# A change to a kernel

A Trainium2 kernel in raw Bass. Each change is traced through the code before it is run; then its result is given, and at the end why.

## The inputs

From the reference program:

~~~python
D_MODEL = 2048
BATCH = 1
SEQ = 256
DEPTH = 1
DEC_BATCH = 8
DEC_SEQ = 4
PAST_LEN = 256
PAGE_SIZE = 128
HEAD_DIM = 128
N_HEADS = D_MODEL // HEAD_DIM
H_A = N_HEADS // 2
H_M = N_HEADS - H_A
W_A = H_A * HEAD_DIM
W_M = H_M * HEAD_DIM
MIX_WIDTH = W_A + W_M
QK_M = 2 * W_M
N_IN = 3 * W_A + H_A + QK_M + 2 * W_M + 2 * H_M
D_FF = 128 * ((8 * D_MODEL // 3 + 127) // 128)
CONV_W = 4
MLSTM_CHUNK = 64
Q_BLOCK = 128
EPS = 1e-6
ATTN_SCALE = HEAD_DIM ** -0.5
kernel_name = 'fox_mlstm_parallel_heads_macaron_step'
~~~

The reference program's inputs, by name, type and shape:

~~~text
x_prompt: float32 [1, 256, 2048]
x_sample: float32 [8, 4, 2048]
cache_k: float32 [1, 20, 128, 8, 128]
cache_v: float32 [1, 20, 128, 8, 128]
cache_logf: float32 [1, 20, 128, 8]
state_conv: float32 [1, 8, 3, 2048]
state_C: float32 [1, 8, 8, 128, 128]
state_n: float32 [1, 8, 8, 128]
state_m: float32 [1, 8, 8]
page_table: int32 [8, 2]
g_ffn1: float32 [1, 2048]
w1_gate: float32 [1, 2048, 5504]
w1_up: float32 [1, 2048, 5504]
w1_down: float32 [1, 5504, 2048]
g_mix: float32 [1, 2048]
w_in: float32 [1, 2048, 7192]
b_fox_f: float32 [1, 8]
b_m_i: float32 [1, 8]
b_m_f: float32 [1, 8]
conv_w: float32 [1, 4, 2048]
conv_b: float32 [1, 2048]
g_q: float32 [1, 128]
g_k: float32 [1, 128]
g_out_a: float32 [1, 8, 128]
g_out_m: float32 [1, 8, 128]
w_out: float32 [1, 2048, 2048]
g_ffn2: float32 [1, 2048]
w2_gate: float32 [1, 2048, 5504]
w2_up: float32 [1, 2048, 5504]
w2_down: float32 [1, 5504, 2048]
~~~

## The kernel

This version passes the check below. Parts that the changes do not touch are left out, as marked.

~~~python
from contextlib import ExitStack
import concourse.bass as bass
from concourse import mybir
from concourse.alu_op_type import AluOpType as ALU
F32 = mybir.dt.float32
F32R = mybir.dt.float32r
I32 = mybir.dt.int32
ACT = mybir.ActivationFunctionType
AX = mybir.AxisListType
P = 128
D = 2048
KD = D // P
TP = 256
NB = 8
TS = 4
SM = NB * TS
T = TP + SM
H = 8
HD = 128
NPG = 2
CHUNK = 23
# ... lines 22 to 27 left out
COL_F_A = 3 * H * HD
COL_M = COL_F_A + H
# ... lines 30 to 35 stand in the diff
EXTW = EXT + NB * EXTS
TT = [(0, P), (1, P), (2, SM)]
class Group:
    def __init__(self, turn, index, nk, real, tiles):
        self.turn, self.index, self.real, self.tiles = turn, index, real, tiles
        self.turns = nk // SLOTS
        self.width = P * len(tiles)
def plan():
    turn, index, out = 0, 0, {}
# ... lines 45 to 53 left out
    for n, part in ((0, swiglu), (0, mixer), (1, ending)):
# ... lines 55 to 59 left out
def build(nc, A, O):
# ... lines 61 to 63 left out
    def sem(name):
        if name not in sems:
            sems[name] = ctx.enter_context(nc.semaphore(name))
        return sems[name]
    def area(side):
        scope = ExitStack()
        return scope, lambda name, shape, dt=F32: scope.enter_context(nc.sbuf_tensor(name, shape, dt, side=side))
# ... lines 71 to 78 left out
    ident, ones = t_("ident", [P, P]), t_("ones", [P, P])
# ... lines 80 to 98 left out
    pages_sb = t_("pages_sb", [1, NB * NPG], I32)
# ... lines 100 to 111 left out
    ps = ctx.enter_context(nc.psum_tensor("ps", [P, NBANK, 512], F32))
    V_FFN, V_MIX, V_CB, V_CW, V_GQ, V_GK, V_GA, V_GM = (0, 32), 16, 48, 64, 128, 129, 130, 138
    scope, l_ = area("left")
    with scope:
        x_rows, vec_rows = l_("x_rows", [P, 3, D]), l_("vec_rows", [P, 2, P])
        g1_rows, lower = l_("g1_rows", [KD, P]), l_("lower", [P, P])
# ... lines 118 to 141 left out
    def swiglu_memory(n):
        scope, l_ = area("left")
        with scope:
            if n == 1:
                l_("x1_offset", [P, 16])
            x = x0 if n == 0 else (l_("x1_hi", [P, KD, T], F32R), l_("x1_lo", [P, KD, T], F32R))
# ... lines 148 to 156 stand in the diff
        n0_rows, m0 = m_("n0_rows", [NB * H, HD]), m_("m0", [H, NB])
        scope, l_ = area("left")
        with scope:
# ... lines 160 to 164 left out
            page = l_("page", [P, 3, H * HD])
# ... lines 166 to 168 left out
            kpT = l_("kpT", [P, 2, H * HD])
            lf_past = l_("lf_past", [P, NB * NPG, H])
            qz = l_("qz", [P, NPG, NB * SM])
            nl_past = xt[:, :, :].rearrange("p r t -> p (r t)")[:, 0:NPG * NB * SM].rearrange("p (c n) -> p c n", c=NPG)
# ... lines 173 to 180 left out
            pz, out_rows = kpT[:, 0, :].rearrange("p (r n) -> p r n", r=4), kpT[:, 1, 0:2 * HD]
            flat = [x[:, :, :].rearrange("p h t -> p (h t)") for x in (qa, ka)]
# ... lines 183 to 188 stand in the diff
        with scope:
# ... lines 190 to 200 left out
            n_new = l_("n_new", [P, 1 + NB, H])
# ... lines 202 to 217 left out
    scope, l_ = area("left")
# ... lines 219 to 221 left out
    w_loaded = [sem(f"w_loaded{s}") for s in range(SLOTS)]
# ... lines 223 to 225 left out
    out_stored = sem("out_stored")
# ... lines 227 to 231 left out
        return next(g.width for g in (OUT_M, OUT_B, OUT_A) if turn >= g.turn - OUT_A.turn)
# ... lines 233 to 238 left out
    def v_loaded(p):
# ... lines 240 to 246 stand in the diff
        return ((), (1, 2), (4,), (6,))[t] if t < 4 else (2 * t,)
# ... lines 248 to 261 left out
    wg, wu, wd = ([tiles_of(A[f"w{n}_{kind}"]) for n in (1, 2)] for kind in ("gate", "up", "down"))
    wi, wo = tiles_of(A["w_in"]), tiles_of(A["w_out"])
    @block.sync
    def _(sp):
        def load_turn(turn, slots, parts, fresh=False):
            for s in slots:
                if not fresh:
                    sp.wait_ge(w_hi_ready, turn * SLOTS + (s + 1 - SLOTS))
                    sp.wait_ge(w_lo_ready, turn * SLOTS + (s + 1 - SLOTS))
                for c, src in parts(s):
                    sp.dma_start(w_raw[:, s, c:c + src.shape[-1]], src).then_inc(w_loaded[s], 32 // len(parts(s)))
        def load_group(g, turn, unit_src, start=0):
# ... lines 274 to 305 left out
        for half in range(2):
            c = slice(half * D // 2, (half + 1) * D // 2)
            sp.dma_start(x_rows[:, 1, c], A["x_prompt"][0, P:2 * P, c]).then_inc(sem(f"x_loaded{half}"), 16)
# ... lines 309 to 311 left out
        def load_mixer(name, count, w, col, meanwhile=None, before_last=None):
# ... lines 313 to 319 left out
            if meanwhile:
                load_turn(g.turn, range(SLOTS), columns(w, col, g.width))
                meanwhile()
                for s in range(SLOTS):
                    sp.wait_ge(sem("sample_pv"), 3 + s + 1)
# ... lines 325 to 328 left out
        def load_state(h):
            sp.dma_start(C_ring[h % 4], A["state_C"][0, :, h, :, :].rearrange("b d e -> d b e")).then_inc(
                sem(f"C_loaded{h % 4}"), 16)
        def load_out():
            a, b, m = OUT_A, OUT_B, OUT_M
            load_turn(a.turn, range(SLOTS), columns(wo, 0, a.width))
            sp.wait_ge(w_used, O_MOST)
            load_state(0)
            load_turn(a.turn + 1, range(2), lambda s: columns(wo, 0, a.width)(SLOTS + s))
            state_traffic()
            load_turn(a.turn + 1, range(2, SLOTS), lambda s: columns(wo, 0, a.width)(SLOTS + s))
            with sp.Fori(0, 2) as i:
                for kt in range(b.turns):
                    load_turn(i * b.turns + (b.turn + kt), range(SLOTS),
                              lambda s: columns(wo, i * b.width + a.width, b.width)(kt * SLOTS + s))
            with sp.Fori(0, 2) as i:
# ... lines 345 to 382 stand in the diff
                    sp.wait_ge(sem("sample_pv"), p - VRING + 1)
                values(p)
        def state_traffic():
            def free_state(h):
                sp.wait_ge(sem(f"C_stored{h % 4}"), 16 * (h // 4 + 1))
            sp.wait_ge(banks_free, NBANK + G_O * NBANK)
            load_state(1)
            sp.wait_ge(w_hi_ready, OUT_A.turn * SLOTS + SLOTS)
            sp.wait_ge(w_lo_ready, OUT_A.turn * SLOTS + SLOTS)
            load_state(2)
            load_state(3)
            for h in range(H):
                sp.wait_ge(sem("C_new"), h + 1)
                sp.dma_start(O["C_sample"][0, :, h, :, :].rearrange("b d e -> d b e"), C_ring[h % 4]).then_inc(
                    sem(f"C_stored{h % 4}"), 16)
                sp.wait_ge(sem("Cp_ready"), h + 1)
                sp.dma_start(O["C_prompt"][0, 0, h, :, :], Cp[:, h % 2, :]).then_inc(sem(f"Cp_stored{h % 2}"), 16)
# ... lines 400 to 409 left out
        for u in (9, 11):
            sp.wait_ge(sem("y_rows_ready_v"), u // 2 + 1)
            sp.dma_start(*y_part(u % 3, 3, 4)).then_inc(sem("y_stored"), 16)
    SUM_QK, SUM_Y, SUM_M = 0, 16, 24
    @block.gpsimd
    def _(pool):
        nc.gpsimd.memset(ones[:, :], 1.0).then_inc(pool_const, 1)
        nc.gpsimd.memset(ident[:, :], 0.0).then_inc(pool_const, 1)
# ... lines 418 to 438 left out
        def small(dst, src):
            pool.dma_start(dst, src).then_inc(small_loaded, 16)
# ... lines 441 to 445 left out
        small(vec_rows[1:2, 1, :], A["g_k"])
        small(vec_rows[2:10, 1, :], A["g_out_a"][0])
        small(vec_rows[10:18, 1, :], A["g_out_m"][0])
        wi_p = A["w_in"][0].rearrange("(k p) n -> p k n", p=P)
# ... lines 450 to 452 left out
        for c, name in enumerate(("b_fox_f", "b_m_f", "b_m_i")):
            small(b_gates[:, c * H:(c + 1) * H], A[name].to_broadcast([P, H]))
        small(pages_sb[:, :], A["page_table"].rearrange("b n -> (b n)").unsqueeze(0))
# ... lines 456 to 461 stand in the diff
            pool.dma_start(lf_past[:, p, :], A["cache_logf"][0][bass.ds(pid, 1), :, :]
# ... lines 463 to 472 left out
        for q in range(4):
            pool.dma_start(conv0_rows[q * SM:q * SM + 3 * NB, :].rearrange("r (c p) -> r c p", c=4),
                           A["state_conv"][0].rearrange("b r (c q p) -> (b r) c q p", q=4, p=P)[:, :, q, :]).then_inc(
                               sem("state_loaded"), 16)
        pool.dma_start(n0_rows[:, :], A["state_n"][0].rearrange("b h d -> (b h) d")).then_inc(sem("state_loaded"), 16)
        pool.dma_start(m0[:, :], A["state_m"][0].rearrange("b h -> h b")).then_inc(sem("state_loaded"), 16)
# ... lines 479 to 486 left out
        for i in range(2):
            half = slice(16 * i, 16 * (i + 1))
# ... lines 489 to 516 left out
        pool.wait_ge(out_stored, 16 * (6 + 4 + 2 + 6))
# ... lines 518 to 527 left out
    def _(act):
        def split_hi(turn, slot, width):
            act.wait_ge(w_loaded[slot], turn * 32 + 32)
            if not (isinstance(turn, int) and turn == 0):
                act.wait_ge(w_used, turn * 2 + (slot // 2 + 1))
            nc.scalar.copy(w_hi[:, slot, 0:width], w_raw[:, slot, 0:width]).then_inc(w_hi_ready, 1)
        def split_turns(g, turn, n, after):
            with act.Fori(1, n) as kt:
                for s in range(SLOTS):
                    split_hi(turn + kt, s, g.width)
            split_pair(turn + n, 0, after)
        def split_pair(turn, s, width):
            split_hi(turn, s, width)
            split_hi(turn, s + 1, width)
# ... lines 542 to 551 left out
        def ya_operand_hi(h):
            act.wait_ge(sem("ya_scaled"), 1 + h + 1)
            nc.scalar.copy(ya_hi[:, h, :], ya[:, h, :]).then_inc(sem("xn_hi"), 1)
        def ym_operand_hi(h):
            act.wait_ge(sem("ym_scaled"), h + 1)
            nc.scalar.copy(ym_hi[:, h, :], vm[:, h, :]).then_inc(sem("xn_hi"), 1)
# ... lines 558 to 566 left out
        def x_square(i, t):
            x_final(act, i, t)
            if t >= 3:
                act.wait_ge(sem("x_added"), (KD - 1) * i + t - 2)
            elif i >= 1:
                act.wait_ge(sem("x_added"), (KD - 1) * i)
# ... lines 573 to 596 left out
        def last_half(i, g, after):
            turn0 = g.turn + g.turns
# ... lines 599 to 607 left out
        def swiglu(n):
            gate = mem[n]["gate"]
            for part in "cab":
                g = groups[f"gu{n}{part}"]
                t0 = TILE0[f"gu{n}{part}"]
                def silus(i):
                    for j in range(len(g.tiles) // 2):
                        act.wait_ge(sem("gate_scaled"), i * 4 + (t0 + j + 1))
                        nc.scalar.activation(gate[:, j, :], gate[:, j, :], ACT.Silu).then_inc(sem("silu_ready"), 1)
# ... lines 617 to 622 left out
                with act.Fori(0, NGRP[part]) as i:
                    turn0 = i * g.turns + g.turn
# ... lines 625 to 635 left out
        act.dma_start(g1_rows[:, :], A["g_ffn1"].rearrange("l (r p) -> (l r) p", p=P)).then_inc(sem("g1_loaded"), 16)
        for half in range(2):
            c = slice(half * D // 2, (half + 1) * D // 2)
            act.dma_start(x_rows[:, 0, c], A["x_prompt"][0, 0:P, c]).then_inc(sem(f"x_loaded{half}"), 16)
            act.dma_start(x_rows[0:SM, 2, c], A["x_sample"].rearrange("b t d -> (b t) d")[:, c]).then_inc(
                sem(f"x_loaded{half}"), 16)
# ... lines 642 to 656 left out
        def natural_copy(dst, bank, i, made, name):
            t, half, n = i // 2, i % 2, TT[i // 2][1]
            act.wait_ge(sem(made), i + 1)
            nc.scalar.copy(dst[0:n, t, half * 512:half * 512 + 512], ps[0:n, bank, :]).then_inc(sem(name), 1)
        for i in range(1, 4):
            turn0 = g.turn + i * g.turns
            for kt in range(g.turns):
# ... lines 664 to 670 stand in the diff
                    head_square(3)
                if i == 2 and kt == 1:
# ... lines 673 to 703 left out
        def pt_copy(h):
            act.wait_ge(sem("pt_done"), h + 1)
# ... lines 706 to 725 stand in the diff
        act.wait_ge(sem("sample_max"), 1)
        for g2 in range(2):
            for k, (c0, src) in enumerate(((0, ps[:, 6, g2 * 256:(g2 + 1) * 256]), (256, ps[:, 1, 384 + g2 * SM:384 + (g2 + 1) * SM]))):
                nc.scalar.activation(Ps[:, g2, c0:c0 + src.shape[-1]], src, ACT.Exp, bias=nmx[:, 0, g2:g2 + 1],
                                     accum_out=den[:, k, g2:g2 + 1]).then_inc(sem("sample_exp"), 1)
        act.wait_ge(sem("sample_pT"), 1)
        nc.scalar.copy(PTs[:, :], ps[:, 0, :]).then_inc(sem("sample_pT_ready"), 1)
        nc.scalar.copy(PTn[:, :], ps[0:SM, 2, 256:512]).then_inc(sem("sample_pT_ready"), 1)
# ... lines 734 to 765 left out
        def conv_rows_copy(b):
            act.wait_ge(sem("conv_rows_done"), b + 1)
            nc.scalar.copy(conv_rows[:, b * 512:(b + 1) * 512], ps[0:27, (7, 4, 5, 6)[b], :]).then_inc(sem("conv_rows_ready"), 1)
        def split_o(step):
            split_pair(IN_O.turn + step // 2, step % 2 * 2, IN_O.width if step < 16 else OUT_A.width)
        for step in range(16):
# ... lines 772 to 791 left out
            if step == 15:
                act.wait_ge(w_used, O_MOST)
                for i in range(2):
                    act.wait_ge(sem("kmsT_done"), i + 1)
                    nc.scalar.copy(kms[:, i * 512:(i + 1) * 512], ps[:, 7 - 2 * i, :]).then_inc(sem("kms_ready"), 1)
# ... lines 797 to 845 left out
        act.wait_ge(out_stored, 12 * 16)
        swiglu(1)
        def y_copy(u):
            act.wait_ge(sem("y_rows_done"), u + 1)
            (t, n), q = TT[u % 3], u // 3
            nc.scalar.copy(y_rows[0:n, t, q * 512:(q + 1) * 512], ps[0:n, 4 + u % 4, :]).then_inc(sem("y_rows_ready"), 1)
        g = groups["down1c"]
        for kt in range(1, 2 * g.turns):
# ... lines 854 to 865 left out
    def _(dve):
# ... lines 867 to 871 left out
        def split_lo(turn, slot, width):
            dve.wait_ge(w_hi_ready, turn * SLOTS + (slot + 1))
            nc.vector.tensor_tensor(w_lo[:, slot, 0:width], w_raw[:, slot, 0:width], w_hi[:, slot, 0:width].bitcast(F32),
                                    ALU.subtract).then_inc(w_lo_ready, 1)
        def split_turns(g, turn, n, after):
            with dve.Fori(1, n) as kt:
# ... lines 878 to 883 stand in the diff
        def rsqrt_mean(i, y, v, tmp, src, width):
# ... lines 885 to 935 left out
        def x_add(i, t):
            dve.wait_ge(sem("x_squared"), KD * i + t + 1)
            if t >= 2:
                dve.wait_ge(sem("x_added"), (KD - 1) * i + t - 1)
            if t >= 1:
                nc.vector.tensor_tensor(x_acc, x_acc, x_sq[t % 2], ALU.add).then_inc(sem("x_added"), 1)
        def first_group(i, g):
# ... lines 943 to 957 left out
            for kt in range(1, g.turns):
# ... lines 959 to 970 left out
                if i >= 1 and kt < 3:
# ... lines 972 to 978 stand in the diff
                nc.vector.tensor_tensor(seq_rows[:, :].rearrange("p (g j t) -> p g j t", g=2, j=4),
# ... lines 980 to 984 left out
        def last_half(i, g, scale, after):
            turn0 = g.turn + g.turns
# ... lines 987 to 1000 left out
        def swiglu(n):
            hid_hi, hid_lo = mem[n]["hid"]
            gate, up = mem[n]["gate"], mem[n]["up"]
            for part in "cab":
                g = groups[f"gu{n}{part}"]
                t0, f0, nj = TILE0[f"gu{n}{part}"], HID0[part], len(g.tiles) // 2
                def scaled(i, turn0):
                    for j in range(nj):
                        wait_bank(dve, g, turn0, i + g.index, 2 * j)
                        nc.vector.tensor_tensor(gate[:, j, :], ps[:, 2 * j, 0:T], rsx[:, :], ALU.mult).then_inc(
                            sem("gate_scaled"), 1)
                        wait_bank(dve, g, turn0, i + g.index, 2 * j + 1)
                        freed = 2 if j < nj - 1 else NBANK - 2 * (nj - 1)
                        nc.vector.tensor_tensor(up[:, j, :], ps[:, 2 * j + 1, 0:T], rsx[:, :], ALU.mult).then_inc(
                            banks_free, freed)
                def hidden(i):
                    dve.wait_ge(banks_free, (i + g.index) * NBANK + 2 * NBANK)
                    for j in range(nj):
                        dve.wait_ge(sem("silu_ready"), i * 4 + (t0 + j + 1))
                        nc.vector.tensor_tensor(up[:, j, :], up[:, j, :], gate[:, j, :], ALU.mult).then_inc(
# ... lines 1021 to 1025 left out
                    for j in range(nj):
                        dve.wait_ge(sem("hid_hi_ready"), i * 4 + (t0 + j + 1))
                        nc.vector.tensor_tensor(hid_lo[:, i * 4 + (f0 + j), :], up[:, j, :],
                                                hid_hi[:, i * 4 + (f0 + j), :].bitcast(F32),
                                                ALU.subtract).then_inc(sem("hid_ready"), 1)
                    dve.wait_ge(sem("hid_ready"), i * 4 + (t0 + nj))
                if part == "c":
                    first_group(2 * n, g)
                    split_pair(g.turn + g.turns, 0, UW)
# ... lines 1035 to 1056 stand in the diff
                residual(d, 0, 0.5)
                split_pair(d.turn + d.turns, 2, groups["down1c"].width)
        def residual(g, half, scale):
            for b in range(NBANK):
                wait_bank(dve, g, half * g.turns + g.turn, half + g.index, b)
                x = X[:, half * NBANK + b, :]
# ... lines 1063 to 1072 left out
        nc.vector.tensor_tensor(head_rows[:, :], ident[:, 0:H], ident[:, SM:SM + H], ALU.add)
# ... lines 1074 to 1078 left out
        nc.vector.tensor_copy(spread[:, :].rearrange("p (j s) -> p j s", j=4),
                              ident[0:SM, 0:SM].unsqueeze(1).to_broadcast([SM, 4, SM]))
        link(nc.vector.memset(one_hot[:, :, :], 0.0))
        for h in range(H):
# ... lines 1083 to 1089 stand in the diff
            x_copy(t)
        x_lo(0, 0)
# ... lines 1092 to 1098 left out
        split_lo(0, 2, g.width)
# ... lines 1100 to 1103 left out
        nc.vector.tensor_reduce(fold[:, :], ident[:, :].rearrange("p (g c) -> p c g", g=4)[:, 0:3 * H, :], AX.X, ALU.add)
        nc.vector.tensor_tensor(w_gates, w_gates, vecs[:, V_MIX:V_MIX + KD].unsqueeze(2).to_broadcast([P, KD, 3 * H]),
                                ALU.mult).then_inc(sem("w_gates_scaled"), 1)
        nc.vector.tensor_copy(sel_apart[:, :, :].rearrange("p (r g) n -> p r g n", r=2),
                              ident[:, :].rearrange("p (g r) -> p r g", g=4)[:, 0:2, :].unsqueeze(3).to_broadcast([P, 2, 4, P]))
        g = groups["in_a"]
        split_pair(g.turn + g.turns, 0, g.width)
        e, a, z, gf = lt[:, 1, :, :], lt[:, 0, :, :], lt[:, 2, :, :], G[:, :, 0:2 * H]
# ... lines 1112 to 1120 stand in the diff
            nc.vector.scalar_tensor_tensor(a, gf, -1.0, gf, ALU.mult, ALU.max).then_inc(sem("abs_ready"), 1)
        def log1p_begin():
# ... lines 1123 to 1145 left out
        def k_norm(h):
            head_norm(h, ka[:, h, :], vecs[:, V_GK:V_GK + 1])(ka[:, h, :]).then_inc(sem("qk_normed"), 1)
        def q_norm(h):
            head_norm(H + h, qa[:, h, :], gq_scaled[:, :])(qa[:, h, :]).then_inc(sem("qk_normed"), 1)
# ... lines 1150 to 1153 left out
        def in_a_out(i):
            for b in range(6):
                wait_bank(dve, g, g.turn + i * g.turns, g.index + i, b)
                dst, j = (qa, ka, ya)[(6 * i + b) // H], (6 * i + b) % H
                ins = nc.vector.tensor_tensor(dst[:, j, :], ps[:, b, 0:T], rsx[:, :], ALU.mult)
                if (i, b) == (3, 5):
# ... lines 1160 to 1165 stand in the diff
        link(ins)
        split_pair(g.turn + g.turns, 2, g.width)
        for i in range(1, 4):
            turn0 = g.turn + i * g.turns
            for kt in range(g.turns):
                if kt >= 1 and (i, kt) != (3, 1):
                    split_pair(turn0 + kt, 2, g.width)
# ... lines 1173 to 1213 left out
                                    ALU.mult).then_inc(sem("p_ready"), 1)
# ... lines 1215 to 1225 stand in the diff
            nc.vector.tensor_tensor(
                qz[:, b % 2, :].rearrange("p (h g q) -> p h g q", h=H, g=NB),
# ... lines 1228 to 1231 left out
        dve.wait_ge(sem("lf_past_loaded"), 16 * NB * NPG)
        for c in range(NPG):
            last = nc.vector.tensor_scalar(
                nl_past[:, c, :].rearrange("p (h b q) -> p h b q", b=NB, h=H),
                lf_past[:, :, :].rearrange("p (b c) h -> p h b c", c=NPG)[:, :, :, c].unsqueeze(3)
                .to_broadcast([P, H, NB, TS]), -1.0, None, ALU.mult)
        last.then_inc(sem("nl_ready"), 1)
        dve.wait_ge(sem("qk_normed"), 2 * H)
        queries_apart(0)
        s_mask(0)
        for h in range(H):
# ... lines 1243 to 1252 stand in the diff
        nc.vector.tensor_reduce(mx[:, 0, :], ps[:, 6, :].rearrange("p (g s) -> p g s", g=2), AX.X, ALU.max)
# ... lines 1254 to 1287 left out
        dve.wait_ge(sem("edges_done"), 1)
        dve.wait_ge(sem("sample_pv"), NB * NPG)
# ... lines 1290 to 1293 left out
        dve.wait_ge(out_stored, 6 * 16)
        nc.vector.memset(ext[:, :, 0:CW - 1], 0.0).then_inc(sem("ext_edges"), 1)
        nc.vector.tensor_copy(
# ... lines 1297 to 1303 stand in the diff
                                R_s[:, :, TS - 1].unsqueeze(2).to_broadcast([H, NB, TS]),
# ... lines 1305 to 1311 left out
        ins = nc.vector.tensor_copy(s_rows[:, 2, :], ws_row[:, TP:T])
# ... lines 1313 to 1385 left out
        def k_weighted(i):
            t, half = i // 2, i % 2
            dve.wait_ge(sem("kT_done"), 6 + i + 1)
            nc.vector.tensor_tensor(
                kmn[:, t, half * 512:(half + 1) * 512].rearrange("p (h d) -> p h d", h=4),
                ps[:, (6, 7, 4, 6)[i], :].rearrange("p (h d) -> p h d", h=4),
                nat[:, 3 + t, 4 * half:4 * half + 4].unsqueeze(2).to_broadcast([P, 4, HD]), ALU.mult).then_inc(sem("kw_ready"), 1)
# ... lines 1393 to 1476 left out
        for h in range(H):
# ... lines 1478 to 1487 left out
            nc.vector.tensor_copy(n_new[:, 0, h:h + 1], ps[:, 3, 256 + HD:257 + HD])
# ... lines 1489 to 1492 left out
            if h >= 2:
# ... lines 1494 to 1500 stand in the diff
        nc.vector.tensor_copy(counts[0:SM, :], ps[0:SM, 7, 0:TP])
# ... lines 1502 to 1574 left out
        dve.wait_ge(out_stored, 12 * 16)
# ... lines 1576 to 1588 left out
        for kt in range(1, 2 * g.turns):
# ... lines 1590 to 1601 left out
    def _(pe):
        mm, tr = nc.tensor.matmul, nc.tensor.transpose
# ... lines 1604 to 1606 left out
        def turn_products(g, turn0, gi, kt, x_hi, x_lo, first, last, x_ready, between=None):
            for pair in range(2):
                slots = [s for s in (2 * pair, 2 * pair + 1) if not (last and 0 < g.real % SLOTS <= s)]
                pe.wait_ge(w_lo_ready, (turn0 + kt) * SLOTS + (2 * pair + 2))
                pe.wait_ge(x_ready[0], kt * SLOTS + (x_ready[1] + slots[-1] + 1))
# ... lines 1612 to 1626 left out
        def group_products(g, i, x_hi, x_lo, x_ready):
            turn0, gi = i * g.turns + g.turn, i + g.index
# ... lines 1629 to 1644 left out
        def first_group(i, g, x_hi, x_lo, x_ready):
# ... lines 1646 to 1651 left out
            if i == 0:
                pe.wait_ge(small_loaded, 16 * 16)
                pe.wait_ge(sem("xT_copied"), KD)
# ... lines 1655 to 1657 left out
                mm(ps[:, 6, 192:224], spread[:, :], ident[0:SM, 0:SM], start=True, stop=True).then_inc(sem("vecT_done"), 1)
            pe.wait_ge(banks_free, NBANK + g.index * NBANK)
            pe.wait_ge(sem("x_added"), (KD - 1) * (i + 1))
# ... lines 1661 to 1682 left out
        def swiglu(n):
            x, hid = mem[n]["x"], mem[n]["hid"]
# ... lines 1685 to 1687 left out
            groups_products(groups[f"down{n}a"], 2, *hid, (hr, 43 * n))
            groups_products(groups[f"gu{n}b"], 5, *x, xr)
            groups_products(groups[f"down{n}b"], 2 - n, *hid, (hr, 43 * n + CHUNK))
        pe.wait_ge(pool_const, 1)
# ... lines 1692 to 1698 stand in the diff
        keep_busy(7, 12)
        swiglu(0)
# ... lines 1701 to 1703 left out
        lf = lambda t, kind, n=P: LF[0:n, t, kind * H:(kind + 1) * H]
        def gates():
            pe.wait_ge(sem("w_gates_scaled"), 1)
            for k in range(KD):
                r = k % 4 * SM
                ins = mm(ps[r:r + SM, 6, 0:T], w_gates_flat[:, k * 3 * H:k * 3 * H + SM], X[:, k, :], start=k < 4, stop=True,
# ... lines 1710 to 1719 stand in the diff
            if h >= 2:
                pe.wait_ge(sem("qk_normed"), h - 1)
            spread_row(ps[:, 6 + h % 2, 0:T], h, [x[:, 1, :] for x in qk_parts], rows=sel_apart).then_inc(sem("spread_done"), 1)
        def q_spread(h):
            pe.wait_ge(sem("qk_normed"), H + h - 1)
# ... lines 1725 to 1727 left out
        def k_natural(i):
            (t, n), half = TT[i // 2], i % 2
            if i < 2:
                pe.wait_ge(sem("qk_normed"), H + 3 + i)
# ... lines 1732 to 1736 left out
        def c_sums():
            pe.wait_ge(sem("qk_normed"), 2 * H - 1)
# ... lines 1739 to 1779 left out
        add = dict(start=False, stop=True, skip_group_check=True)
# ... lines 1781 to 1809 left out
        def probs_t(h):
# ... lines 1811 to 1813 left out
            for c in range(3):
                ins = tr(ps[:, 2 + h % 2, c * P:(c + 1) * P], Sm[:, h % 2, c * P:(c + 1) * P], ident[:, :])
            ins.then_inc(sem("pt_done"), 1)
        def values(h):
            pe.wait_ge(sem("pt_ready"), h + 1)
            if h >= 1:
                pe.wait_ge(sem("ya_ready"), h)
# ... lines 1821 to 1845 stand in the diff
        scores(0)
# ... lines 1847 to 1851 left out
        pe.wait_ge(sem("kn_ready"), 6)
# ... lines 1853 to 1867 stand in the diff
        tr(ps[:, 4, T:T + NB * H], n0_rows[:, :], ident[0:NB * H, 0:NB * H])
# ... lines 1869 to 1873 left out
        for bank, up, one, up4 in ((3, neg_upper, neg_ones, neg_upper4), (4, upper, ones, upper4)):
# ... lines 1875 to 1887 left out
        ins.then_inc(sem("edges_done"), 1)
# ... lines 1889 to 1893 left out
        ins.then_inc(sem("sample_pT"), 1)
# ... lines 1895 to 1901 left out
        for p in range(NB * NPG):
            pe.wait_ge(*v_loaded(p))
            pe.wait_ge(sem("pz_ready"), p + 1)
            for h in range(H):
                r = h % 4 * SM
                ins = mm(ps[r:r + SM, 2, h // 4 * HD:(h // 4 + 1) * HD], pz[:, p % 4, h * SM:(h + 1) * SM],
                         v_page[p % VRING][:, h * HD:(h + 1) * HD], **add)
            ins.then_inc(sem("sample_pv"), 1)
            if 2 <= p < 6:
                ya_sum(p + 2)
# ... lines 1912 to 1918 stand in the diff
            if step == 0 and b == 2:
# ... lines 1920 to 1923 left out
        for kt in range(g.turns):
# ... lines 1925 to 2046 left out
        add = dict(start=False, skip_group_check=True)
# ... lines 2048 to 2090 left out
        for h in range(H):
            mm(ps[:, 6, h * SM:(h + 1) * SM], vmn[0:SM, 2, h, 0:HD], Ws[:, h, :], start=h == 0, stop=True, skip_group_check=True)
# ... lines 2093 to 2099 stand in the diff
            mm(ps[0:H, 6, TP:2 * TP], ident[2 * SM:3 * SM, 2 * SM:2 * SM + H], counts[2 * SM:3 * SM, :], start=True,
               stop=True).then_inc(sem("counts_summed"), 1)
# ... lines 2102 to 2134 left out
        g, hr = groups["down1c"], (sem("hid_ready"), 43 + CHUNK)
# ... lines 2136 to 2161 left out
def kernel(**inputs):
# ... lines 2163 to 2166 left out
    arrays, A, O = {}, {}, {}
    for name, value in inputs.items():
        a = _np.ascontiguousarray(value)
        arrays[f"in_{name}"] = a
        A[name] = nc.dram_tensor(f"in_{name}", a.shape, mybir.dt.from_np(a.dtype), kind="ExternalInput").ap()
    for name, shape in _OUTS:
        O[name] = nc.dram_tensor(f"out_{name}", shape, F32, kind="ExternalOutput").ap()
# ... lines 2174 to 2176 left out
~~~

## The check

Each version is built for the chip and then run in the instruction-level simulator with its race detector on. The run must end, and the outputs must be finite and agree with the reference within bounds. A version can fail by a data race, a semaphore race, a deadlock, NaN or inf, wrong values, a read of memory that it has not written, or a refusal by the build. The simulator fills memory that was never written with NaN and refuses most reads of bytes that still belong to an earlier tile.

## Change 1, to the kernel above

~~~diff
--- before.py
+++ after.py
@@ -30,6 +30,8 @@
 COL_I_M = N_IN - 2 * H
 UW = 1024
 SLOTS = 4
+KEY_HEADS = 8
+KEY_LOADS = 16 * 4 * 8 // KEY_HEADS
 NBANK = 8
 EXT = CW - 1 + TP
 EXTS = CW - 1 + TS
@@ -148,9 +150,13 @@
             l_(f"hid_offset{n}", [P, 16 if n == 0 else 8])
             hid_hi = l_(f"hid_hi{n}", [P, CHUNK, T], F32R)
             l_(f"hid_apart{n}", [P, 32])
-            return dict(x=x, hid=(hid_hi, l_(f"hid_lo{n}", [P, CHUNK, T], F32R)),
-                        gate=l_(f"gate{n}", [P, 4, T]), up=l_(f"up{n}", [P, 4, T]))
+            memory = dict(x=x, hid=(hid_hi, l_(f"hid_lo{n}", [P, CHUNK, T], F32R)),
+                          gate=l_(f"gate{n}", [P, 4, T]), up=l_(f"up{n}", [P, 4, T]))
+            if n == 0:
+                memory.update(key_blocks=l_("key_blocks", [P, 2, H * HD]), key_turned=l_("key_turned", [P, 2, H * HD]))
+            return memory
     mem = [swiglu_memory(0)]
+    keys_t = nc.dram_tensor("keys_t", (NB * NPG, HD, H * P), F32, kind="Internal").ap()
     scope_mixer, m_ = area("left")
     with scope_mixer:
         ya = m_("ya", [P, H, T])
@@ -183,6 +189,8 @@
             v_page = ([kn[:, i, :] for i in range(3)] + [w_raw[:, i, :] for i in range(SLOTS)] + [page[:, (NB * NPG + i) % 3, :] for i in range(3)]
                       + [x[:, i * H * HD:(i + 1) * H * HD] for x in flat for i in range(2)])
             VRING = len(v_page)
+            key_page = [page[:, i, :] for i in range(3)] + [kpT[:, i, :] for i in range(2)]
+            KRING = len(key_page)
             PTs, PTn = l_("PTs", [P, 512]), l_("PTn", [SM, 256])
             Ps = l_("Ps", [P, 2, T])
         scope, l_ = area("left")
@@ -240,7 +248,7 @@
         slot = p % VRING
         if 7 <= slot < 10:
             i = (NB * NPG + slot - 7) % 3
-            return sem(f"page_loaded{i}"), 16 * (len(range(i, NB * NPG, 3)) + 1)
+            return sem(f"page_loaded{i}"), 16 * (len(range(i, NB * NPG, KRING)) + 1)
         return sem(f"v_loaded{slot}"), 16 * (p // VRING + 1)
     X_OP = (mem[0]["x"], (xm_hi, xm_lo), mem[1]["x"])
     def conv_first(t):
@@ -345,38 +353,38 @@
                 for kt in range(m.turns):
                     load_turn(i * m.turns + (m.turn + kt), range(SLOTS),
                               lambda s: columns(wo, i * m.width, m.width)(H + kt * SLOTS + s))
-        def load_page(cache, p, dst, loaded):
-            pid = sp.value_load(pages_sb[0:1, p:p + 1], min_val=0, max_val=cache.shape[1] - 1)
-            sp.dma_start(dst, cache[0][bass.ds(pid, 1), :, :, :].rearrange("a s h d -> (a s) (h d)")).then_inc(
-                loaded, 16)
+        def keys(p):
+            if p >= KRING:
+                sp.wait_ge(sem("sT_done"), p - KRING + 1)
+            sp.dma_start(key_page[p % KRING], keys_t[p]).then_inc(sem(f"page_loaded{p % KRING}"), 16)
+        def values(p):
+            pid = sp.value_load(pages_sb[0:1, p:p + 1], min_val=0, max_val=A["cache_v"].shape[1] - 1)
+            sp.dma_start(v_page[p % VRING], A["cache_v"][0][bass.ds(pid, 1), :, :, :].rearrange("a s h d -> (a s) (h d)")
+                         ).then_inc(v_loaded(p)[0], 16)
         def load_first_pages():
             sp.wait_ge(small_loaded, 16 * 16)
+            for slot in range(2):
+                sp.wait_ge(sem(f"keys_stored{slot}"), 16 * NB)
             sp.wait_ge(banks_free, NBANK + G_A * NBANK)
             for p in range(3):
-                load_page(A["cache_k"], p, page[:, p, :], sem(f"page_loaded{p}"))
+                keys(p)
         def load_pages():
-            def keys(p):
-                sp.wait_ge(sem("kpT_done"), 2 * (p - 2))
-                load_page(A["cache_k"], p, page[:, p % 3, :], sem(f"page_loaded{p % 3}"))
-            def values(p):
-                load_page(A["cache_v"], p, v_page[p % VRING], v_loaded(p)[0])
-            for p in range(3, 6):
-                keys(p)
+            sp.wait_ge(sem("qk_normed"), 2 * H)
+            keys(3)
+            keys(4)
             for s in range(SLOTS):
                 sp.wait_ge(w_hi_ready, groups["in_m"].turn * SLOTS + (s + 1))
                 sp.wait_ge(w_lo_ready, groups["in_m"].turn * SLOTS + (s + 1))
                 values(3 + s)
-                keys(6 + s)
-            sp.wait_ge(out_stored, 6 * 16)
-            for p in range(3):
+            for p in range(KRING, NB * NPG):
+                keys(p)
+                if p == 6:
+                    sp.wait_ge(out_stored, 6 * 16)
+                if p in (6, 8, 10):
+                    values((p - 6) // 2)
+            for p in range(7, 10):
+                sp.wait_ge(sem("sT_done"), (12, 13, 16)[p - 7])
                 values(p)
-                keys(10 + p)
-            for p in range(13, NB * NPG):
-                keys(p)
-            for p in range(7, 10):
-                sp.wait_ge(sem("kpT_done"), 2 * (NB * NPG - 9 + p))
-                values(p)
-            sp.wait_ge(sem("sT_done"), NB * NPG)
             sp.wait_ge(sem("new_keys"), 1)
             for p in range(10, NB * NPG):
                 if p >= VRING:
@@ -456,6 +464,20 @@
         def store(dst, src):
             pool.dma_start(dst, src).then_inc(out_stored, 16)
         pool.wait_ge(small_loaded, 16 * 16)
+        def key_store(p):
+            pool.wait_ge(sem("key_turned"), p + 1)
+            pool.dma_start(keys_t[p], mem[0]["key_turned"][:, p % 2, :]).then_inc(sem(f"keys_stored{p % 2}"), 16)
+        for p in range(NB * NPG):
+            if p >= 2:
+                key_store(p - 2)
+            pid = pool.value_load(pages_sb[0:1, p:p + 1], min_val=0, max_val=A["cache_k"].shape[1] - 1)
+            page_blocks = A["cache_k"][0][bass.ds(pid, 1), :, :, :].rearrange("o (c r) h (a j) -> a (o r) h c j", c=4, a=4)
+            for a in range(4):
+                for h2 in range(0, H, KEY_HEADS):
+                    pool.dma_start(mem[0]["key_blocks"][a * SM:(a + 1) * SM, p % 2, h2 * HD:(h2 + KEY_HEADS) * HD].rearrange("r (h c j) -> r h c j", c=4, j=SM),
+                                   page_blocks[a][:, h2:h2 + KEY_HEADS]).then_inc(sem(f"key_loaded{p % 2}"), 16)
+        key_store(NB * NPG - 2)
+        key_store(NB * NPG - 1)
         pool.wait_ge(banks_free, NBANK + G_A * NBANK)
         for p in range(NB * NPG):
             pid = pool.value_load(pages_sb[0:1, p:p + 1], min_val=0, max_val=A["cache_logf"].shape[1] - 1)
@@ -664,7 +686,7 @@
                 if kt >= 1:
                     split_pair(turn0 + kt, 2, g.width)
                 if i == 1 and kt == 2:
-                    act.wait_ge(sem("abs_ready"), 1)
+                    act.wait_ge(sem("abs_ready"), 2)
                     nc.scalar.activation(lt[:, 1, :, :], lt[:, 0, :, :], ACT.Exp, scale=-1.0).then_inc(sem("abs_exp"), 1)
                 if i == 1 and kt == 3:
                     head_square(2)
@@ -706,20 +728,13 @@
             if h >= 2:
                 act.wait_ge(sem("o_done"), h - 1)
             nc.scalar.copy(PT[:, h % 2, :], ps[:, 2 + h % 2, 0:384]).then_inc(sem("pt_ready"), 1)
-        def keys_copy(p):
-            act.wait_ge(sem("kpT_done"), 2 * p + 1)
-            if p >= 2:
-                act.wait_ge(sem("sT_done"), p - 1)
-            nc.scalar.copy(kpT[:, p % 2, 0:512], ps[:, 5, :]).then_inc(sem("kpT_lo"), 1)
         def ya_square(j):
             act.wait_ge(sem("ya_ready"), j + 1)
             act.wait_ge(sem("sum_done"), SUM_Y + j - 3)
             nc.scalar.activation(sq_ring[(SUM_Y + j) % 4][:, 0:TP], ya[:, j, 0:TP], ACT.Square).then_inc(sem("sq_ready"), 1)
         for h in range(H):
             p_exp(h)
-            keys_copy(2 * h)
             pt_copy(h)
-            keys_copy(2 * h + 1)
         for j in range(4):
             ya_square(j)
         act.wait_ge(sem("o_done"), H)
@@ -878,6 +893,21 @@
                 for s in range(SLOTS):
                     split_lo(turn + kt, s, g.width)
             split_pair(turn + n, 0, after)
+        def turn_keys(loaded, stored, slot):
+            dve.wait_ge(sem(f"key_loaded{slot}"), loaded)
+            if stored is not None:
+                dve.wait_ge(sem(f"keys_stored{slot}"), stored)
+            nc.vector.transpose(mem[0]["key_turned"][:, slot, :], mem[0]["key_blocks"][:, slot, :]).then_inc(
+                sem("key_turned"), 1)
+        def split_turns_with_keys(g, turn, i, after):
+            for kt in range(1, g.turns):
+                for s in range(SLOTS):
+                    split_lo(turn + kt, s, g.width)
+                if kt < 3:
+                    turn_keys(i * KEY_LOADS + 2 * KEY_LOADS, i * 16 + 16, kt - 1)
+            split_pair(turn + g.turns, 0, after)
+        def turn_page(p):
+            turn_keys(KEY_LOADS * (p // 2 + 1), 16 * (p // 2) if p >= 2 else None, p % 2)
         def split_pair(turn, s, width):
             split_lo(turn, s, width)
             split_lo(turn, s + 1, width)
@@ -972,7 +1002,7 @@
                     for t in range(EARLY + 4 * kt - 4, EARLY + 4 * kt):
                         x_lo(i, t)
             if i == 0:
-                dve.wait_ge(sem("vecT_done"), 1)
+                dve.wait_ge(sem("vecT_done"), 2)
                 link(nc.vector.tensor_copy(vecs[:, KD:146], ps[:, 6, KD:146]))
                 nc.vector.tensor_copy(seq_half[:, :], ps[:, 6, 160:162])
                 dve.wait_ge(pool_const, 6)
@@ -1035,22 +1065,34 @@
                     scaled(0, g.turn)
                     split_pair(g.turn + g.turns, 2, UW)
                     hidden(0)
+                    if n == 0:
+                        turn_page(0)
+                        turn_page(1)
                     continue
                 with dve.Fori(0, NGRP[part]) as i:
                     turn0 = i * g.turns + g.turn
-                    split_turns(g, turn0, g.turns, UW)
+                    if (n, part) == (0, "a"):
+                        split_turns_with_keys(g, turn0, i, UW)
+                    else:
+                        split_turns(g, turn0, g.turns, UW)
                     scaled(i, turn0)
                     split_pair(turn0 + g.turns, 2, UW)
                     hidden(i)
                 if part == "a":
                     d = groups[f"down{n}a"]
                     first_half(d, 0.5)
+                    if n == 0:
+                        turn_page(12)
                     split_turns(d, d.turn + d.turns, d.turns, UW)
                     residual(d, 1, 0.5)
                     split_pair(d.turn + 2 * d.turns, 2, UW)
+                    if n == 0:
+                        turn_page(13)
             d = groups[f"down{n}b"]
             if n == 0:
+                turn_page(14)
                 first_half(d, 0.5)
+                turn_page(15)
                 last_half(1, d, 0.5, groups["in_a"].width)
             else:
                 split_turns(d, d.turn, d.turns, groups["down1c"].width)
@@ -1083,7 +1125,7 @@
             nc.vector.memset(one_hot[:, h, h:h + 1], 1.0)
         nc.vector.tensor_copy(sel[:, :, :], ident[:, 0:H].unsqueeze(2).to_broadcast([P, H, P])).then_inc(banks_free, NBANK)
         g = groups["gu0c"]
-        dve.wait_ge(sem("g1T_done"), 1)
+        dve.wait_ge(sem("vecT_done"), 1)
         nc.vector.tensor_copy(vecs[:, 0:KD], ps[:, 0, 0:KD]).then_inc(sem("g1_ready"), 1)
         dve.wait_ge(sem("g1_ready"), 1)
         for t in range(4):
@@ -1112,9 +1154,9 @@
         def gates_to_rows():
             dve.wait_ge(sem("gates_done"), 1)
             nc.vector.tensor_tensor(gates_row[:, :], ps[:, 6, 0:T], rsx[:, :], ALU.mult).then_inc(
-                sem("gates_row_ready"), 1)
+                sem("abs_ready"), 1)
         def gates_biased():
-            dve.wait_ge(sem("gates_t_done"), 1)
+            dve.wait_ge(sem("gates_done"), 2)
             nc.vector.tensor_tensor(G[:, 0:2, :], ps[:, 7, 0:48].rearrange("p (t g) -> p t g", t=2),
                                     b_gates[:, :].unsqueeze(1).to_broadcast([P, 2, 3 * H]), ALU.add)
             link(nc.vector.tensor_tensor(G[0:SM, 2, :], ps[0:SM, 7, 48:72], b_gates[0:SM, :], ALU.add))
@@ -1160,6 +1202,8 @@
                     ins.then_inc(sem("in_a_read"), 1)
                 else:
                     ins.then_inc(banks_free, 1 if b < 5 else 3)
+        for slot in range(2):
+            dve.wait_ge(sem(f"keys_stored{slot}"), 16 * NB)
         in_a_out(0)
         for x in neg_c_parts:
             ins = nc.vector.tensor_scalar(x[:, :], ones[:, 0:1].to_broadcast([P, TP]), 0.0, None, ALU.mult)
@@ -1215,11 +1259,6 @@
         def o_copy(h):
             dve.wait_ge(sem("o_done"), h + 1)
             nc.vector.tensor_copy(ya[:, h, 0:TP], ps[:, 4, 0:TP]).then_inc(sem("ya_ready"), 1)
-        def keys_copy(p):
-            dve.wait_ge(sem("kpT_done"), 2 * p + 2)
-            if p >= 2:
-                dve.wait_ge(sem("sT_done"), p - 1)
-            nc.vector.tensor_copy(kpT[:, p % 2, 512:1024], ps[:, 7, :]).then_inc(sem("kpT_hi"), 1)
         def queries_apart(b):
             if b >= 2:
                 dve.wait_ge(sem("sT_done"), NPG * (b - 1))
@@ -1243,10 +1282,8 @@
             p_norm(h)
             if h + 1 < NB:
                 queries_apart(h + 1)
-            keys_copy(2 * h)
             if h + 1 < H:
                 s_mask(h + 1)
-            keys_copy(2 * h + 1)
             if h >= 1:
                 o_copy(h - 1)
         dve.wait_ge(sem("sT_done"), NB * NPG)
@@ -1297,7 +1334,7 @@
             ext[:, :, EXT:EXTW].rearrange("p j (b r) -> p j b r", r=EXTS)[:, :, :, 0:CW - 1],
             ps[:, 7, :].rearrange("p (j r) -> p j r", j=2 * H)[:, :, 0:3 * NB].rearrange("p j (b r) -> p j b r", b=NB)
             ).then_inc(sem("ext_edges"), 1)
-        dve.wait_ge(sem("sample_oT"), 1)
+        dve.wait_ge(sem("sample_pT"), 2)
         nc.vector.tensor_copy(ya[:, :, TP:T], ps[:, 6, 0:256].rearrange("p (h s) -> p h s", h=H)).then_inc(
             sem("ya_ready"), 1)
         nc.vector.tensor_tensor(ws_row[:, TP:T].rearrange("h (b t) -> h b t", t=TS), r_s,
@@ -1494,7 +1531,7 @@
                 ya_operand_lo(h - 2)
         ya_operand_lo(H - 2)
         ya_operand_lo(H - 1)
-        dve.wait_ge(sem("nT_done"), 1)
+        dve.wait_ge(sem("edges_done"), 2)
         nc.vector.tensor_copy(vm[:, :, TP:T], ps[:, 6, 0:256].rearrange("p (h s) -> p h s", h=H)).then_inc(sem("h_sample"), 1)
         nc.vector.tensor_copy(n_rows[:, 0, :], ps[0:NB * H, 6, 256:256 + HD]).then_inc(sem("n_rows_ready"), 1)
         nc.vector.tensor_copy(n_rows[0:H, 1, :], ps[0:H, 6, 256 + HD:512]).then_inc(sem("n_rows_ready"), 1)
@@ -1692,7 +1729,7 @@
         keep_busy(7, 7)
         pe.wait_ge(pool_const, 4)
         pe.wait_ge(sem("g1_loaded"), 16)
-        tr(ps[:, 0, 0:KD], g1_rows[:, :], ident[0:KD, 0:KD]).then_inc(sem("g1T_done"), 1)
+        tr(ps[:, 0, 0:KD], g1_rows[:, :], ident[0:KD, 0:KD]).then_inc(sem("vecT_done"), 1)
         keep_busy(7, 18)
         for t in range(4):
             x_transpose(t)
@@ -1710,10 +1747,10 @@
                          skip_group_check=True)
             ins.then_inc(sem("gates_done"), 1)
         def gates_to_columns():
-            pe.wait_ge(sem("gates_row_ready"), 1)
+            pe.wait_ge(sem("abs_ready"), 1)
             for t, n in TT:
                 ins = mm(ps[0:n, 7, t * 3 * H:(t + 1) * 3 * H], gates_row[:, t * P:t * P + n], fold[:, :], start=True, stop=True)
-            ins.then_inc(sem("gates_t_done"), 1)
+            ins.then_inc(sem("gates_done"), 1)
         def k_spread(h):
             if h == 0:
                 pe.wait_ge(sem("root_ready"), 1)
@@ -1821,25 +1858,14 @@
             mm(ps[:, 4, 0:TP], vn[:, 0, h * HD:(h + 1) * HD], PT[:, h % 2, 0:TP], start=True, stop=True)
             mm(ps[:, 4, P:TP], vn[:, 1, h * HD:(h + 1) * HD], PT[:, h % 2, TP:384], start=False, stop=True,
                skip_group_check=True).then_inc(sem("o_done"), 1)
-        def keys_t(p):
-            pe.wait_ge(sem(f"page_loaded{p % 3}"), 16 * (p // 3 + 1))
-            if p >= 1:
-                pe.wait_ge(sem("kpT_lo"), p)
-                pe.wait_ge(sem("kpT_hi"), p)
-            for half in range(2):
-                for i in range(4):
-                    c = (4 * half + i) * HD
-                    ins = tr(ps[:, 5 + 2 * half, i * P:(i + 1) * P], page[:, p % 3, c:c + HD], ident[:, :])
-                ins.then_inc(sem("kpT_done"), 1)
         def page_scores(p):
             b, c = p // NPG, p % NPG
-            pe.wait_ge(sem("kpT_lo"), p + 1)
-            pe.wait_ge(sem("kpT_hi"), p + 1)
+            pe.wait_ge(sem(f"page_loaded{p % KRING}"), 16 * (p // KRING + 1))
             pe.wait_ge(sem("qz_ready"), b + 1)
             for h in range(H):
                 r, col = h % 4 * SM, h // 4 * 256 + c * P
                 ins = mm(ps[r:r + SM, 6, col:col + P], qz[:, b % 2, h * SM:(h + 1) * SM],
-                         kpT[:, p % 2, h * HD:(h + 1) * HD], **add)
+                         key_page[p % KRING][:, h * P:(h + 1) * P], **add)
             ins.then_inc(sem("sT_done"), 1)
         pe.wait_ge(banks_free, G_M * NBANK + 1)
         pe.wait_ge(sem("neg_c_ready"), 1)
@@ -1853,15 +1879,13 @@
         page_decays()
         pe.wait_ge(sem("vn_ready"), 6)
         for h in range(H):
-            keys_t(2 * h)
             if 1 <= h < H - 1:
                 scores(h + 1)
             page_scores(2 * h)
+            page_scores(2 * h + 1)
             probs_t(h)
-            keys_t(2 * h + 1)
             if h >= 1:
                 values(h - 1)
-            page_scores(2 * h + 1)
         values(H - 1)
         pe.wait_ge(sem("state_loaded"), 6 * 16)
         pe.wait_ge(sem("ya_ready"), H)
@@ -1912,7 +1936,7 @@
         pe.wait_ge(sem("out_rows_ready"), 1)
         for g2 in range(2):
             ins = tr(ps[:, 6, g2 * P:(g2 + 1) * P], out_rows[:, g2 * HD:(g2 + 1) * HD], ident[:, :])
-        ins.then_inc(sem("sample_oT"), 1)
+        ins.then_inc(sem("sample_pT"), 1)
         pe.wait_ge(sem("ext_edges"), 2)
         g, xr = groups["in_m"], (sem("xn_ready"), 16)
         def ya_sample_sums(step, b):
@@ -2093,7 +2117,7 @@
         for h in range(H):
             mm(ps[:, 6, h * SM:(h + 1) * SM], kmn[:, 0, h * HD:(h + 1) * HD], seq_rows[:, :], stop=True, **add)
         tr(ps[0:NB * H, 6, 256:256 + HD], n_new[:, 1:1 + NB, :].rearrange("p b h -> p (b h)"), ident[:, :])
-        tr(ps[0:H, 6, 256 + HD:512], n_new[:, 0, :], ident[:, :]).then_inc(sem("nT_done"), 1)
+        tr(ps[0:H, 6, 256 + HD:512], n_new[:, 0, :], ident[:, :]).then_inc(sem("edges_done"), 1)
         def counts_sums():
             pe.wait_ge(sem("counts_ready"), 1)
             mm(ps[0:H, 6, 0:TP], head_rows[0:2 * SM, :], counts[0:2 * SM, :], start=True, stop=True)
~~~

### Trace

1. Hunks in order.
- Constants `KEY_HEADS = 8`, `KEY_LOADS = 64`.
- `swiglu_memory(0)` gains `key_blocks` and `key_turned`, [128, 2, 1024] fp32 each. A DRAM tensor `keys_t` (16, 128, 1024) is added.
- `key_page` is a ring of 5 (3 of `page`, 2 of `kpT`), and `v_loaded` counts with `KRING`.
- SP: `keys`, `values`, and new orders in `load_first_pages` and `load_pages`.
- Pool: loads of key blocks and stores to `keys_t`.
- ACT and DVE: `keys_copy` is removed. DVE gains `turn_keys`, placed in SwiGLU 0, and a wait on `keys_stored` before `in_a_out(0)`.
- PE: `keys_t(p)` transposes (banks 5 and 7) are removed, and `page_scores` reads `key_page`.
- Semaphore merges: `g1T_done` into `vecT_done`, `gates_row_ready` into `abs_ready`, `gates_t_done` into `gates_done`, `sample_oT` into `sample_pT`, `nT_done` into `edges_done`.

2. Layout. The source splits s = c*32 + r and d = a*32 + j. Partition a*32+r receives K[c*32+r, h, a*32+j] at column h*128+c*32+j. The Trainium skill's VectorE page states that its transpose works on independent 32×32 blocks. So `key_turned[a*32+j, h*128+c*32+r]` holds that value, which is partition d, column h*128+s. `page_scores` slices `h * P:(h + 1) * P` and contracts over d. The values and head order match the old `kpT`. Both operands are fp32 in SBUF over 128 partitions, and the destination of each DMA stays within partitions a*32..a*32+31 through dim 0.

3. DMA shape. Each of four DMAs has shape [32, 8, 4, 32] on both sides, with runs of 128 bytes and 1024 runs. Is merging `(o r)` legal when o is not adjacent in stride? o has count 1, so no address depends on its stride. How the builder treats it is not printed. SP and Pool may both issue copies from DRAM at a register offset, and no cast is made.

4. Space. SwiGLU 0 grows by 16384 bytes per partition. SwiGLU 1 has `x1_hi` and `x1_lo`, 2*16*288*4 = 36864 bytes, in the same area, so the peak there remains larger than the new one, counting the left area alone, without the `x0` of SwiGLU 0.

5. Load counts. Four DMAs of 16 give 64 = `KEY_LOADS` per page. `turn_page(0)` and `turn_page(1)` wait for 64 with no store wait. In the loop, i = 0 gives slot 0 `loaded` 128, `stored` 16, page 2; slot 1 gives page 3. Trip i = 2 gives 256 and 48, pages 6 and 7. i = 4 gives 384 and 80, pages 10 and 11. Is the trip count 5? CHUNK is 23 and D_FF is 43 tiles; part b has 5 groups of 4 = 20, so c and a fill 23. `HID0` and `NGRP` are not printed, but 3 + 5*4 = 23 fits. Then pages 12 (448, 96), 13, 14 and 15 (512, 112): sixteen turns in total.

6. Pool against DVE. For p = 2, `key_store(0)` waits `key_turned` 1, so the read of `key_blocks` slot 0 is over before the load of page 2. For p = 15, `key_store(13)` waits 14, the same relation. Turn p waits for store p-2, issued by Pool before load p, so no cycle arises. Two loads of one slot are never in flight together, so `key_loaded` 128 has only one meaning.

7. DRAM order. SP waits `keys_stored0` and `keys_stored1` at 16*8 = 128 before the first `keys(p)`. All 16 stores are then landed. This also orders the loads into `page` after every store of `key_turned`.

8. Reuse of the old area. `key_turned` starts at 64+26496+128+26496+4608+4608+8192 = 70592 bytes into the left area and ends at 78784. DVE waits for both stores before `in_a_out(0)`. Does Pool wait? After `key_store(15)` it waits only `banks_free`, then loads `lf_past` and later state rows. `banks_free` does not prove that stores 14 and 15 have read their source, and the DMA page says that placing DMAs on one queue is no order for dependent bytes. The question is whether `lf_past` overlaps 70592..78784. Known earlier tiles are `ya` 9216, `n0_rows` and `m0` 544, `page` 12288 and `kpT` 8192; by their shapes `qa`, `ka`, `kn`, `vn` add 43008. That is 73248 plus tiles whose lines are left out, at two places. The address cannot be formed, so this stays an open exposure.

9. Rings. `keys(5)` waits `sT_done` 1, `keys(10)` waits 6, `keys(15)` waits 11: each is the page that last read the slot. PE waits 16*(p//5+1): 16 for p = 0, 32 for p = 5, 64 for p = 15. `values(7)` lands in `page[:, 1]`, last key page 11, waits 12, and its load count is 3+1 = 4. `values(8)`: page 12, waits 13, count 4. `values(9)`: page 15, waits 16, count 5. Values 10..13 into `qa`/`ka` follow the wait for 16 on SP. `pz` and `out_rows` in `kpT` are written after DVE waits `sT_done` 16.

10. `keys(3)` and `keys(4)` write `kpT` after `qk_normed` 16, and the stores of `key_turned` are already over. Earlier aliases of `kpT`, if any, are in lines left out.

11. Removed waits on PE. Bank 2+h%2: `values(h-2)` waited `pt_ready` h-1 before `probs_t(h)`. Bank 4: `ya_ready` h remains. Score banks: `probs_t(h-1)` consumed the normalized h-1 result before `scores(h+1)`, as far as its lines show.

12. Removed waits on DVE. Could `s_mask(2)` touch `Sm` slot 0 while `probs_t(0)` reads it? `queries_apart(2)` waits `sT_done` 2, which now comes before `probs_t(0)`. But masked scores 2 need `scores(2)`, issued in h = 1 after `probs_t(0)`, and matmuls complete in program order. For later h, `o_copy(h-2)` waits `values(h-2)`, itself after `probs_t(h-1)`. `qz` slot reuse keeps `sT_done` 2(b-1).

13. Liveness. At h, `page_scores(2h+1)` needs `qz_ready` h+1, produced in DVE's trip h-1 after `p_norm(h-1)`, which needs scores h-1 and no later scores. SP's `out_stored` 96 sits after `keys(6)`; the pages on PE do not feed those six stores as printed. No cycle is seen.

14. Merges. Each merged semaphore has one incrementing engine: PE for `vecT_done` (1, 2), `gates_done`, `sample_pT`, `edges_done`; DVE for `abs_ready`. Waits at 1 keep the first event, waits at 2 take the second. `edges_done` keeps DVE's wait at 1 before the state phase, so each wait has a single meaning.

15. Weighing. The counts, the layout, the rings and the order on PE all hold. The riskiest new access is `key_turned` read by the last stores against Pool's `lf_past` load, whose overlap is not shown; against SP and DVE it is closed by `sp.wait_ge(sem(f"keys_stored{slot}"), 16 * NB)` and its DVE twin. The forecast is a pass, with a data race at that place as the main alternative.

Verdict before the run: it passes the check (chance of passing: 68 in 100).

### Result

The version passed the check. It also gave the right result on a Trainium2 chip.

## Why change 1 passed

A near version failed with a semaphore race:

~~~text
SemaphoreRace: DVE (I-4848) waits for semaphore $149 key_loaded >= 64, which can be met by Pool (I-1870) (incremented it to 16), Pool (I-1875) (incremented it to 32), Pool (I-1880) (incremented it to 48), Pool (I-1885) (incremented it to 64) and also by Pool (I-1899) (incremented it to 80), Pool (I-1904) (incremented it to 96), Pool (I-1909) (incremented it to 112), Pool (I-1914) (incremented it to 128): on hardware the wait may pass after either.
~~~

From that version to this one (the hunks that bear on the fault; 7 others are left out):

~~~diff
--- before.py
+++ after.py
@@ -32,4 +32,5 @@
 SLOTS = 4
 KEY_HEADS = 8
+KEY_LOADS = 16 * 4 * 8 // KEY_HEADS
 NBANK = 8
 EXT = CW - 1 + TP
@@ -363,5 +364,6 @@
         def load_first_pages():
             sp.wait_ge(small_loaded, 16 * 16)
-            sp.wait_ge(sem("keys_stored"), 16 * NB * NPG)
+            for slot in range(2):
+                sp.wait_ge(sem(f"keys_stored{slot}"), 16 * NB)
             sp.wait_ge(banks_free, NBANK + G_A * NBANK)
             for p in range(3):
@@ -465,5 +467,5 @@
         def key_store(p):
             pool.wait_ge(sem("key_turned"), p + 1)
-            pool.dma_start(keys_t[p], mem[0]["key_turned"][:, p % 2, :]).then_inc(sem("keys_stored"), 16)
+            pool.dma_start(keys_t[p], mem[0]["key_turned"][:, p % 2, :]).then_inc(sem(f"keys_stored{p % 2}"), 16)
         for p in range(NB * NPG):
             if p >= 2:
@@ -474,5 +476,5 @@
                 for h2 in range(0, H, KEY_HEADS):
                     pool.dma_start(mem[0]["key_blocks"][a * SM:(a + 1) * SM, p % 2, h2 * HD:(h2 + KEY_HEADS) * HD].rearrange("r (h c j) -> r h c j", c=4, j=SM),
-                                   page_blocks[a][:, h2:h2 + KEY_HEADS]).then_inc(sem("key_loaded"), 16 * KEY_HEADS // H)
+                                   page_blocks[a][:, h2:h2 + KEY_HEADS]).then_inc(sem(f"key_loaded{p % 2}"), 16)
         key_store(NB * NPG - 2)
         key_store(NB * NPG - 1)
@@ -893,7 +895,7 @@
             split_pair(turn + n, 0, after)
         def turn_keys(loaded, stored, slot):
-            dve.wait_ge(sem("key_loaded"), loaded)
+            dve.wait_ge(sem(f"key_loaded{slot}"), loaded)
             if stored is not None:
-                dve.wait_ge(sem("keys_stored"), stored)
+                dve.wait_ge(sem(f"keys_stored{slot}"), stored)
             nc.vector.transpose(mem[0]["key_turned"][:, slot, :], mem[0]["key_blocks"][:, slot, :]).then_inc(
                 sem("key_turned"), 1)
@@ -903,8 +905,8 @@
                     split_lo(turn + kt, s, g.width)
                 if kt < 3:
-                    turn_keys(i * 128 + 64 * (kt + 2), i * 32 + 16 * kt, kt - 1)
+                    turn_keys(i * KEY_LOADS + 2 * KEY_LOADS, i * 16 + 16, kt - 1)
             split_pair(turn + g.turns, 0, after)
         def turn_page(p):
-            turn_keys(64 * (p + 1), 16 * (p - 1) if p >= 2 else None, p % 2)
+            turn_keys(KEY_LOADS * (p // 2 + 1), 16 * (p // 2) if p >= 2 else None, p % 2)
         def split_pair(turn, s, width):
             split_lo(turn, s, width)
@@ -1201,5 +1203,6 @@
                 else:
                     ins.then_inc(banks_free, 1 if b < 5 else 3)
-        dve.wait_ge(sem("keys_stored"), 16 * NB * NPG)
+        for slot in range(2):
+            dve.wait_ge(sem(f"keys_stored{slot}"), 16 * NB)
         in_a_out(0)
         for x in neg_c_parts:
~~~

The weak place is `key_loaded`. Pool issues the block loads of pages 0 and 1 with no wait between them, four DMAs of 16 each, and the DMA page of the Trainium skill says that DMAs on one queue need not complete in issue order.

The near version counted both pages on one `sem("key_loaded")`. The message lists increments to 16, 32, 48 and 64 and also those to 80 through 128 as able to meet `>= 64`. With four increments of 16 per page, these are the loads of pages 0 and 1. A turn could then read blocks of page 0 that had not landed.

The passing version uses `sem(f"key_loaded{p % 2}")`. Before page 2 is loaded into slot 0, `key_store(0)` waits `key_turned` 1, and that turn had waited for all 64. So only one page's loads are ever open on each semaphore. The thresholds follow: `i * KEY_LOADS + 2 * KEY_LOADS` gives 128 for page 2, and `KEY_LOADS * (p // 2 + 1)` gives 512 for pages 14 and 15.

`keys_stored` is split too. Turn p waits for store p-2, so each store count also has one meaning. SP and DVE wait for 16*8 = 128 on both. The rule comes from the message and that page.

The trace in hindsight. The forecast was right. Step 6 decided it: turn, store and load are chained per slot, so "two loads of one slot are never in flight together".

Step 5 guessed the five trips from left-out `HID0` and `NGRP`. Steps 8 and 10 rested on left-out tiles and aliases. Step 3 left open how the builder treats `(o r)`.

The result shows that the build accepts the rearrangement, and that the checker found no race between the last stores and Pool's later loads. The chip's right result shows no harm there in that run, but it does not prove an order on every schedule.

To carry over. When DMAs fill a ring of slots, several slots are in flight at once with no order between them, and a wait is meant for one slot alone, check that each slot has its own semaphore and that the next load of a slot waits, directly or through a chain, for the full count of the previous one.
